# A change to a kernel

A Trainium2 kernel in raw Bass. Each change is traced through the code before it is run; then its result is given, and at the end why.

## The inputs

From the reference program:

~~~python
D_MODEL = 1024
BATCH = 1
SEQ = 256
DEPTH = 2
D_MLSTM = D_MODEL
N_MLSTM_HEADS = 4
MLSTM_HEAD_DIM = D_MLSTM // N_MLSTM_HEADS
D_CONV = D_MODEL
N_CONV_GROUPS = 8
D_MIX = D_MLSTM + D_CONV
D_IN_PROJ = 2 * D_MLSTM + 2 * D_CONV
MLSTM_CONV_K = 4
CONFORMER_CONV_K = 31
CHUNK = 128
D_FF = 4 * D_MODEL
N_ADA = 6
EPS = 1e-6
DEPTH_2 = 1
MEM_LEN = 256
RMS_EPS = 1e-6
NEG_INF = -1e30
FORCE = 1e6
POOL_WINDOWS = (2, 4, 8, 16)
POOL_GROUPS = len(POOL_WINDOWS)
POOL_GROUP_DIM = D_MODEL // 8
POOL_WIDTH = POOL_GROUPS * POOL_GROUP_DIM
NSA_HEADS = 16
NSA_KV_HEADS = 4
NSA_GROUP = NSA_HEADS // NSA_KV_HEADS
HEAD_DIM = 64
NSA_WIDTH = NSA_HEADS * HEAD_DIM
KV_WIDTH = NSA_KV_HEADS * HEAD_DIM
CMP_LEN = 32
CMP_STRIDE = 16
SEL_BLOCK = 64
N_SELECT = 16
WINDOW = 512
NSA_Q_BLOCK = 64
X_HEADS = 4
X_HEAD_DIM = 128
X_WIDTH = X_HEADS * X_HEAD_DIM
N_BUCKETS = 32
MAX_DISTANCE = 128
PEER_HEADS = 8
N_KEYS = 128
N_EXPERTS = N_KEYS * N_KEYS
PEER_QDIM = 256
PEER_HALF = PEER_QDIM // 2
def setup_inputs(seed=0):
    out = dict(first_inputs(seed))
    for name, value in second_inputs(seed + 1).items():
        if name != "x":
            out[name + "_2"] = value
    return out
def setup_inputs(seed=0):
    import zlib
    import numpy as np
    out = dict(_drawn_inputs(seed))
    spreads = {}
    factors = {'b_conv_m': 5.224,
     'g_mh': 3.716,
     'b_dw': 3.966,
     'g_cn': 2.967,
     'b_cn': 8.0,
     'pe_k_2': 64.0,
     'g_mem_2': 8.0,
     'g_ffn_2': 5.874,
     'rel_bias_2': 3.061,
     'pool_scale_2': 3.895}
    for name, (base, spread) in spreads.items():
        noise = np.random.default_rng([zlib.crc32(name.encode()), seed]).standard_normal(out[name].shape)
        drawn = base * np.exp(spread * noise) if base else spread * noise
        out[name] = __import__('jax').numpy.asarray(drawn.astype(out[name].dtype))
    for name, factor in factors.items():
        out[name] = (out[name] * factor).astype(out[name].dtype)
    return out
~~~

## The kernel

This version passes the check below. Parts that the changes do not touch are left out, as marked.

~~~python
from contextlib import ExitStack
import concourse.bass as bass
import numpy as np
from concourse import mybir
ALU = mybir.AluOpType
ACT = mybir.ActivationFunctionType
AX = mybir.AxisListType
F32 = mybir.dt.float32
U32 = mybir.dt.uint32
P = 128
T = 256
D = 1024
CT = D // P
DEPTH = 2
H = 4
# ... lines 16 to 19 left out
NEG = -1e30
EPS = 1e-6
SLOT = 2048
# ... lines 23 to 28 stand in the diff
B_CONV_M, G_MH, B_DW, G_CN, B_CN = 80, 88, 96, 104, 112
W_DW, W_CONV = 120, 368
NPC = 400
NH, G, R, HD = 16, 4, 4, 64
N_BUCKETS = 32
CMP_LEN, CMP_STRIDE = 32, 16
NCMP = (T - CMP_LEN) // CMP_STRIDE + 1
POOL_WINDOWS = (2, 4, 8, 16)
XH = 4
KV0, GN0, QX0, GM0 = 1536, 3072, 3120, 3632
PH, TOPK = 8, 16
# ... lines 40 to 102 left out
def lay_out(a):
    def cols(v):
        return v.reshape(-1, P).T
# ... lines 106 to 112 stand in the diff
    out["cols2"] = np.concatenate([cols(v) for v in (a["g_mix_2"][0], a["g_mem_2"][0], a["pool_scale_2"][0])], axis=1)
    out["pe_cols"] = np.stack([np.concatenate([a[n][0].T, a[n][0].T]) for n in ("pe_k_2", "pe_v_2")], axis=1)
    out["x_cols"] = by_partition(a["x"][0].T).reshape(P, CT, T)
# ... lines 116 to 148 left out
def build_program(nc, a, out):
    ctx = ExitStack()
    with ctx:
        def sb(name, shape, dt=F32):
            return ctx.enter_context(nc.sbuf_tensor(name, shape, dt))
        ring = sb("ring", [P, RING, SLOT])
        xT = sb("xT", [P, CT, T])
        hT = sb("hT", [P, CT, T])
        tmp = sb("tmp", [P, CT, T])
        region = sb("region", [P, 32768])
        at = 0
# ... lines 160 to 170 left out
        c_act = cut(1024)
# ... lines 172 to 184 left out
        bias_w = piece(16896, 512)
# ... lines 186 to 195 left out
        bias = [piece(26624, 2048).rearrange("p (h t) -> p h t", h=NH), piece(28672, 4096).rearrange("p (h t) -> p h t", h=NH)]
# ... lines 197 to 216 left out
        def small_piece(lo, n, rows=P):
            return small[0:rows, lo:lo + n]
        pc = sb("pc", [P, DEPTH, NPC])
        modc = sb("modc", [P, DEPTH, 48])
        mod_scale = sb("mod_scale", [P, DEPTH, 4, CT])
# ... lines 222 to 227 stand in the diff
        eps_col = sb("eps_col", [P, 1])
        causal = sb("causal", [P, 2, T])
        wpg = small_piece(1504, 512).rearrange("p (g d) -> p g d", g=4)
        pick = small_piece(2048, 1024, CT).rearrange("p (h q) -> p h q", h=CT)
        sums = sb("sums", [P, 16])
        x_sum, y_sum, xy_sum, yg_sum = (sums[:, 2 * k:2 * k + 2] for k in range(4))
        y_inv, x_inv, t_sum, x_pos = (sums[:, 2 * k:2 * k + 2] for k in range(4, 8))
        gates = small_piece(3328, 256, 2 * H)
        vrow = small_piece(0, 256, CT)
        to_row = sb("to_row", [P, CT, CT])
# ... lines 238 to 244 stand in the diff
        wlog = small_piece(0, 512).rearrange("p (s t) -> p s t", s=2)
        sT = small_piece(512, 512).rearrange("p (s t) -> p s t", s=2)
        en_b = small_piece(1024, 256)
        den = small_piece(1280, 256)
        pc2 = sb("pc2", [P, 20])
        pe_T = sb("pe_T", [P, 2, CMP_LEN])
# ... lines 251 to 259 left out
        rc = piece(19456 + 2048 + 2048 + 0, 1024).rearrange("p (g t) -> p g t", g=4)
        mstat = sb("mstat", [P, 2, 2])
# ... lines 262 to 272 left out
        gsum = sb("gsum", [P, 2 * PH])
# ... lines 274 to 279 left out
        ms = [ctx.enter_context(nc.psum_tensor(f"ms{i}", [P, 2, T], F32)) for i in range(2)]
        sems = {}
        def sem(name):
            if name not in sems:
                sems[name] = ctx.enter_context(nc.semaphore(name))
            return sems[name]
        ring_full = [sem(f"ring_full{i}") for i in range(RING)]
# ... lines 287 to 292 left out
        MERGE_BANKS, GATE_BANK, banks = [], None, 60 * DEPTH
# ... lines 294 to 296 left out
        GATE_BANK = banks
        banks += 6
        for (g, s), names in zip(UNITS, FILL):
# ... lines 300 to 310 left out
            banks += 1
        MERGE_BANKS += [(banks + k) % 2 for k in range(4)]
        block = ctx.enter_context(nc.Block())
# ... lines 314 to 337 stand in the diff
            sp.dma_start(g_fin, a["g_final_2"].partition_broadcast(P)).then_inc(sem("g_fin_in"), 16)
            sp.wait_ge(sem("u_used"), SLOTS)
            for s in range(2):
                sp.wait_ge(sem("out_ready"), s + 1)
                sp.dma_start(out[0, P * s:P * s + P, :], h_tok[:, s, :]).then_inc(sem("out_done"), 16)
            sp.wait_ge(sem("out_done"), 32)
        @block.gpsimd
        def _(pool):
# ... lines 346 to 363 left out
            nc.gpsimd.affine_select(out=has[:, :], in_=has[:, :], compare_op=ALU.is_ge, fill=0.0, base=-(CMP_LEN - 1),
# ... lines 365 to 371 stand in the diff
                pool.dma_start(ada_in[:, n % ADA_BUFS], a["ada_rest"][n]).then_inc(sem(f"ada_full{n % ADA_BUFS}"), 16)
            pool.wait_ge(sem("mod_kept"), 5)
            pool.dma_start(memtok, a["mem_2"][0].rearrange("(s p) d -> p s d", p=P)).then_inc(sem("mem_in"), 16)
            pool.wait_ge(sem("head_done"), H * DEPTH)
            pool.dma_start(onehot[0:N_BUCKETS, :], a["onehot"]).then_inc(sem("bias_in"), 16)
            pool.dma_start(rel[0:N_BUCKETS, :], a["rel_bias_2"]).then_inc(sem("bias_in"), 16)
# ... lines 378 to 385 stand in the diff
                n = P * (s + 1)
# ... lines 387 to 396 stand in the diff
# ... lines 397 to 413 left out
        def _(pe):
# ... lines 415 to 417 left out
            def take_bank(by="proj_drained", other=False):
                nonlocal bank
                if bank >= 2 and not other:
                    pe.wait_ge(sem(emptied_at[bank - 2][0]), emptied_at[bank - 2][1])
                emptied[by] += 1
                emptied_at.append((by, emptied[by]))
                bank += 1
                return pj[(bank - 1) % 2]
            def ring_slot(job):
                n = job_at[job]
                pe.wait_ge(ring_full[n % RING], full_at[n])
                return ring[:, n % RING, :]
# ... lines 430 to 435 left out
            def spread_x():
                nonlocal spreads
                spreads += 1
                pe.wait_ge(sem("x_diag_ready"), spreads)
                nc.tensor.matmul(ms[1][:, 0, :], ones[:, :], x_diag, start=True, stop=True).then_inc(sem("x_spread"), 1)
            def norm_pair(n):
# ... lines 442 to 447 left out
# ... lines 448 to 459 stand in the diff
                    i = nc.tensor.matmul(b[:, m, :], w[:, k, P * m:P * m + P], hT[:, k, :], start=(k == 0), stop=(k == CT - 1))
                if m == 1:
                    i.then_inc(sem("slot_used"), 1)
            def wide(name, l, js, first_wait=None):
                if first_wait is not None:
                    banks = [take_bank(), take_bank()]
                    ws = [ring_slot((name, l, j)).rearrange("p (k n) -> p k n", n=256) for j in js[:2]]
                    for k in range(CT):
                        pe.wait_ge(sem("h_ready"), first_wait + k + 1)
                        for w, b in zip(ws, banks):
                            for m in range(2):
                                i = nc.tensor.matmul(b[:, m, :], w[:, k, P * m:P * m + P], hT[:, k, :], start=(k == 0 and m == 0), stop=(k == CT - 1 and m == 1))
                            if k == CT - 1:
                                i.then_inc(sem("slot_used"), 1)
                    js = js[2:]
                for j in js:
# ... lines 476 to 486 stand in the diff
# ... lines 487 to 529 left out
                for h in range(H):
                    hn = l * H + h
# ... lines 532 to 580 left out
                        i.then_inc(sem("slot_used"), 1)
# ... lines 582 to 612 left out
                for j in range(16):
                    w = ring_slot(("w_ff2", l, j)).rearrange("p (k n) -> p k n", n=P)
                    if l == DEPTH - 1 and j == 4:
# ... lines 616 to 618 left out
                                i = nc.tensor.transpose(st[:, c, P * s:P * s + P], memtok[:, s, P * c:P * c + P], ident[:, :])
# ... lines 620 to 626 stand in the diff
                        kk = 16 * (j % 2) + k
                        i = nc.tensor.matmul(b[:, 0, :], w[:, k, :], U[:, kk, :], start=(kk == 0), stop=(kk == 31))
                    i.then_inc(sem("slot_used"), 1)
# ... lines 630 to 632 left out
            def columns(name, src, by="proj_drained", k_tiles=CT, tiles=(0, 1), last=True):
# ... lines 634 to 638 left out
                if last:
                    i.then_inc(sem("slot_used"), 1)
# ... lines 641 to 648 left out
                i.then_inc(sem("slot_used"), 1)
            firsts = [(second_slot(name).rearrange("p (k n) -> p k n", k=CT), take_bank()) for name in ("kcmp", "vcmp")]
            for k in range(CT):
                pe.wait_ge(sem("h_ready"), 4 * CT + k + 1)
# ... lines 653 to 656 left out
                        i.then_inc(sem("slot_used"), 1)
# ... lines 658 to 663 left out
                i.then_inc(sem("slot_used"), 1)
# ... lines 665 to 751 left out
            tokens("memv1", memT)
# ... lines 753 to 759 stand in the diff
                        for k in range(2):
                            i = nc.tensor.matmul(b[:, k, :], wpg[:, 2 * m + k, :], win[0][:, 2 * m + k, :], start=True, stop=True)
# ... lines 762 to 798 left out
                            i.then_inc(sem("slot_used"), 1)
                        else:
                            pe.wait_ge(sem("acc_made"), 2)
                            pe.sem_inc(sem("slot_used"), 1)
# ... lines 803 to 838 left out
                i.then_inc(sem("slot_used"), 1)
# ... lines 840 to 872 left out
        def _(act):
            steps = 0
            def link(i):
                nonlocal steps
                steps += 1
                i.then_inc(sem("act_step"), 1)
                act.wait_ge(sem("act_step"), steps)
# ... lines 880 to 886 stand in the diff
                act.wait_ge(sem("x_sum_kept"), stds)
                nc.scalar.activation(x_inv, x_pos, ACT.Sqrt, bias=eps_col[:, 0:1], scale=1.0 / D).then_inc(sem("x_std"), 1)
            def norm_pair(n):
                act.wait_ge(sem("sums_kept"), n + 1)
                nc.scalar.activation(y_inv, y_sum, ACT.Sqrt, bias=eps_col[:, 0:1], scale=1.0 / D).then_inc(sem("y_std"), 1)
# ... lines 892 to 897 left out
            nc.scalar.activation(c_act, c_act, ACT.Silu).then_inc(sem("c_ready"), 1)
            act.wait_ge(sem("x_in"), 16)
# ... lines 900 to 907 stand in the diff
                    act.wait_ge(sem("slot_used"), job_at[job] + 1)
# ... lines 909 to 916 left out
            def finish_h(l, shift):
                nonlocal h_tiles
                for c in range(CT):
                    h_tiles += 1
                    act.wait_ge(sem("h_scaled"), h_tiles)
                    nc.scalar.activation(hT[:, c, :], hT[:, c, :], ACT.Identity, bias=modc[:, l, shift + c:shift + c + 1]).then_inc(sem("h_ready"), 1)
            def drain_y(l, which, c, job, other=None):
                nonlocal bank
                n = 2 * l + which - 2
                act.wait_ge(sem("slot_used"), job_at[job] + 1)
                src = (other or pj[bank % 2])[:, 0, :]
                nc.scalar.activation(y[:, c, :], src, ACT.Copy, scale=mod_scale[:, l, which, c:c + 1]).then_inc(sem("y_kept"), 1)
# ... lines 929 to 934 left out
            def drain_u(l, js):
                for j in js:
# ... lines 937 to 942 stand in the diff
# ... lines 943 to 945 left out
                drain_u(l, W_IN_ORDER[10:12])
# ... lines 947 to 955 left out
                nc.scalar.activation(gates[:, :], ms[0][0:2 * H, 0, :], ACT.Identity, bias=bg[:, 0:1]).then_inc(sem("gates_kept"), 1)
# ... lines 957 to 961 left out
                nc.scalar.activation(fgr[:, 2, :], fgr[:, 1, :], ACT.Ln, bias=ones[0:H, 0:1]).then_inc(sem("softplus"), 1)
# ... lines 963 to 967 left out
                for h in range(H):
                    hn = l * H + h
# ... lines 970 to 988 left out
                for c in range(CT):
                    if c % 2 == 0:
                        act.wait_ge(sem("gn_scaled"), 4 * l + c // 2 + 1)
                    nc.scalar.activation(U[:, 16 + c, :], U[:, 16 + c, :], ACT.Silu, bias=pc[:, l, B_CN + c:B_CN + c + 1],
                                         scale=pc[:, l, G_CN + c:G_CN + c + 1]).then_inc(sem("mix_ready"), 1)
                for c in range(CT):
                    if c == 0:
                        act.wait_ge(sem("mod_kept"), 2 if l == 0 else 5)
# ... lines 997 to 999 left out
                for j in range(16):
                    link_dst = U[:, 2 * j:2 * j + 2, :]
                    act.wait_ge(sem("slot_used"), job_at[("w_ff1", l, j)] + 1)
# ... lines 1003 to 1005 left out
                if l == DEPTH - 1:
# ... lines 1007 to 1009 left out
                    nc.scalar.activation(mstat[:, 1, :], mstat[:, 0, :], ACT.Sqrt, bias=eps_col[:, 0:1], scale=1.0 / D).then_inc(sem("mem_std"), 1)
                act.wait_ge(sem("mod_kept"), 4 if l == 0 else 5)
                for c in range(CT):
# ... lines 1013 to 1023 stand in the diff
                act.wait_ge(sem("slot_used"), job_at[(name, 2, 0)] + 1)
# ... lines 1025 to 1028 left out
                return nc.scalar.activation(dst, src, func).then_inc(sem("proj_drained"), 1)
# ... lines 1030 to 1035 stand in the diff
            act.sem_inc(sem("cmpT_kept"), 1)
# ... lines 1037 to 1044 left out
            nc.scalar.activation(bgate[:, :, :].rearrange("p s n -> p (s n)"), pj[bank_of()][:, 0, 0:96], ACT.Sigmoid).then_inc(sem("proj_drained"), 1)
            bank += 1
            act.wait_ge(sem("cmp_made"), 1)
            nc.scalar.copy(cmp_rows, ms[1][0:2 * NCMP, 0, :]).then_inc(sem("cmp_kept"), 1)
# ... lines 1049 to 1051 left out
            nc.scalar.copy(cmpc[:, 1].rearrange("p g c -> p (g c)"), ms[1][:, 0, 32:32 + 2 * NCMP]).then_inc(sem("cmp_kept"), 1)
            drain2(qxT[:, 2:4, :], "qx1")
            act.wait_ge(sem("cmp_made"), 3)
            nc.scalar.copy(vc[:, :, :].rearrange("p g e -> p (g e)"), ms[1][0:NCMP, 1, :]).then_inc(sem("cmp_kept"), 1)
# ... lines 1056 to 1103 left out
            for u, (g, s) in enumerate(UNITS):
# ... lines 1105 to 1132 left out
                act.sem_inc(sem("o_kept"), 1)
            act.sem_inc(sem("attention_done"), 1)
# ... lines 1135 to 1137 left out
            def keep_query(j):
                nonlocal bank
                act.wait_ge(sem("slot_used"), job_at[(f"peer_q{j}", 2, 0)] + 1)
                nc.scalar.copy(qpT[:, 2 * j:2 * j + 2, :], pj[bank_of()][:, :, :]).then_inc(sem("qp_kept"), 1)
                act.wait_ge(sem("qp_kept"), j + 2)
                act.sem_inc(sem("proj_drained"), 1)
                bank += 1
            def keep_scores(j):
                act.wait_ge(sem("sub_scores"), j + 2)
                nc.scalar.copy(s_sb[:, j].rearrange("p c t -> p (c t)"), ms[j % 2][:, :, :].rearrange("p a t -> p (a t)")).then_inc(sem("sub_scores_kept"), 1)
# ... lines 1148 to 1154 stand in the diff
                    act.wait_ge(sem("hp_ready"), 2 * s + hf + 1)
                    act.sem_inc(sem("proj_drained"), 1)
                    bank += 1
                act.wait_ge(sem("x_turned"), 1)
                nc.scalar.copy(x_tok[:, s, :], acc[:, s, :]).then_inc(sem("x_tok_kept"), 1)
                act.wait_ge(sem("query0_made"), s + 1)
                nc.scalar.copy(qpT[:, 0:2, P * s:P * s + P], pj[bank_of()][:, :, 0:P]).then_inc(sem("qp_kept"), 1)
                act.wait_ge(sem("qp_kept"), s + 1)
                act.sem_inc(sem("proj_drained"), 1)
                bank += 1
                act.wait_ge(sem("sub_scores"), s + 1)
                nc.scalar.copy(s_sb[:, 0, 2 * s:2 * s + 2, :], ms[0][:, s, :].rearrange("p (q t) -> p q t", q=2)).then_inc(sem("sub_scores_kept"), 1)
            for j in range(1, AHEAD):
                keep_query(j)
                keep_scores(j)
# ... lines 1170 to 1176 stand in the diff
                for g, (first, size) in enumerate(GROUPS):
# ... lines 1178 to 1183 left out
                    for m in range(first, first + size):
                        if m >= NDIAG:
                            act.wait_ge(sem("v_used"), m - NDIAG + 1)
                        nc.scalar.activation(diag[:, m % NDIAG, :], ident[:, :], ACT.Copy, scale=wgt[:, u, m % TOPK:m % TOPK + 1]).then_inc(sem("diag_ready"), 1)
# ... lines 1188 to 1198 left out
        def _(dve):
            steps = 0
            invs = 0
# ... lines 1202 to 1206 left out
            def link(i):
                dve.wait_ge(sem("dve_step"), count(i))
# ... lines 1209 to 1218 stand in the diff
                    i = nc.vector.tensor_scalar(x_diag[:, P * s:P * s + P], ident[:, :], x_inv[:, s:s + 1], None, ALU.mult)
                i.then_inc(sem("x_diag_ready"), 1)
            def over_channels(t):
                return t.unsqueeze(1).broadcast_to([P, CT, T])
            def col(l, at, c):
# ... lines 1224 to 1235 stand in the diff
                for c in range(CT):
# ... lines 1237 to 1250 left out
            def norm_pair(n, then):
# ... lines 1252 to 1255 left out
                link_to(nc.vector.reciprocal(y_inv, y_inv), "y_inv_ready", n + 1)
                link(nc.vector.tensor_tensor(t_sum, yg_sum, y_inv, ALU.mult))
# ... lines 1258 to 1263 stand in the diff
                    return count(nc.vector.tensor_tensor(y[:, c, :], y[:, c, :], ms[0][:, 0, :], ALU.mult))
                scaled = [scale_y(0)]
                for c in range(CT):
                    dve.wait_ge(sem("dve_step"), scaled[c])
                    nc.vector.tensor_tensor(xT[:, c, :], xT[:, c, :], y[:, c, :], ALU.add).then_inc(sem("x_ready"), 1)
# ... lines 1269 to 1291 left out
            def short_conv(l):
                dve.wait_ge(sem("proj_drained"), 60 * l + 10)
                for h in range(H):
# ... lines 1295 to 1304 stand in the diff
                    dve.wait_ge(sem(f"ada_full{n % ADA_BUFS}"), 16 * (n // ADA_BUFS + 1))
                    for m in range(2):
                        ada_tile(ada_in[:, n % ADA_BUFS, m, :])
            def modulation(l, first, last_col, kinds):
                dve.wait_ge(sem("ada_used"), ADA_TILES * l + last_col)
                link(nc.vector.tensor_tensor(modc[:, l, first:last_col], mod_sum[:, ADA_TILES * l + first:ADA_TILES * l + last_col], pc[:, l, B_ADA + first:B_ADA + last_col], ALU.add))
                for n in kinds:
                    src, g, one = ((8, G_PRE_MIX, 1.0), (32, G_PRE_MLP, 1.0), (16, G_POST_MIX, 0.0), (40, G_POST_MLP, 0.0))[n]
                    i = nc.vector.scalar_tensor_tensor(mod_scale[:, l, n, :], modc[:, l, src:src + 8], one, pc[:, l, g:g + 8], ALU.add, ALU.mult)
# ... lines 1314 to 1343 stand in the diff
                link(nc.vector.tensor_tensor(lrow[:, 2, :], gates[0:H, :], lrow[:, 3, :], ALU.subtract))
                link(nc.vector.tensor_tensor_scan(lrow[:, 0, :], lrow[:, 2, :], zrow[:, :], 0.0, ALU.max, ALU.add))
                nc.vector.tensor_scalar(rows[:, 0, :], lrow[:, 0, :], -1.0, None, ALU.mult)
                nc.vector.tensor_tensor(lrow[:, 1, :], lrow[:, 3, :], lrow[:, 0, :], ALU.add).then_inc(sem("m_ready"), 1)
                dve.wait_ge(sem("rcol_kept"), l + 1)
                for h in range(H):
                    hn = l * H + h
                    dve.wait_ge(sem("en_kept"), hn + 1)
# ... lines 1352 to 1354 left out
                    dve.wait_ge(sem("w_ready"), hn + 1)
                    dve.wait_ge(sem("scores_made"), hn + 1)
# ... lines 1357 to 1368 stand in the diff
                        i = nc.vector.scalar_tensor_tensor(tmp[:, 2 * h + e, :], st[:, h, :], -1.0 / DH, tmp[:, 2 * h + e, :], ALU.mult, ALU.add)
                    i.then_inc(sem("hm_centred"), 1)
                dve.wait_ge(sem("var_std"), 2 * l + 1)
                nc.vector.reciprocal(vrow, vrow).then_inc(sem("var_inverse"), 1)
# ... lines 1373 to 1390 left out
                nc.vector.reciprocal(vrow, vrow).then_inc(sem("var_inverse"), 1)
# ... lines 1392 to 1405 left out
                if l == DEPTH - 1:
                    dve.wait_ge(sem("mem_std"), 1)
                    link(nc.vector.reciprocal(mstat[:, 1, :], mstat[:, 1, :]))
                    for t in range(2):
# ... lines 1410 to 1419 stand in the diff
                        src = cmpT[:, m, g, 16 * hf:16 * hf + 16 * NCMP].rearrange("p (c i) -> p c i", i=16)
                        i = nc.vector.tensor_tensor(blk[:, m, g, :, 16 * hf:16 * hf + 16], src,
                                                    pe_T[:, m, 16 * hf:16 * hf + 16].unsqueeze(1).broadcast_to([P, NCMP, 16]), ALU.add)
# ... lines 1423 to 1427 left out
            def merge(job, tiles, branch, how):
# ... lines 1429 to 1438 left out
                nc.vector.tensor_tensor(dst, dst, g, ALU.add).then_inc(sem("merge_drained"), 1)
# ... lines 1440 to 1482 left out
# ... lines 1483 to 1489 stand in the diff
                    nc.vector.tensor_copy(dst[:, k:4, 0:sh], src[:, k:4, 0:sh])
                    link(nc.vector.tensor_tensor(dst[:, k:4, sh:T], src[:, k:4, sh:T], src[:, k:4, 0:T - sh], ALU.add))
# ... lines 1492 to 1516 left out
            for j in range(2):
                for k in range(2):
                    done = ("half_slot", 2 + j + 1, MERGE_BANKS[8 + 2 * j + k]) if k == 0 else ("slot_used", job_at[(f"x_out{j}", 2, 0)] + 1, MERGE_BANKS[8 + 2 * j + k])
                    merge(done, 4 * j + 2 * k, 2, "more")
            dve.wait_ge(sem("merge_drained"), 12)
# ... lines 1522 to 1528 stand in the diff
                h, t = divmod(u, 2)
# ... lines 1530 to 1532 left out
            def retrieve_pairs(u):
# ... lines 1534 to 1540 left out
                dve.sem_inc(sem("best_ready"), 1)
            def retrieve_ids(u):
# ... lines 1543 to 1556 left out
                nc.vector.scalar_tensor_tensor(ids[:, TOPK * u:TOPK * u + TOPK], part[:, 0, lo:hi], float(P), part[:, 1, lo:hi],
                                               ALU.mult, ALU.add).then_inc(sem("ids_ready"), 1)
            for u in range(AHEAD):
                norm_tokens(u)
                retrieve_tops(u)
# ... lines 1562 to 1568 stand in the diff
                coming, at_slot = n // TOPK + AHEAD, n % TOPK
# ... lines 1570 to 1576 left out
                if n < SLOTS:
# ... lines 1578 to 1580 left out
                    nc.vector.tensor_tensor_reduce(row, row, h_tok[:, u % 2, :], 1.0, 0.0, ALU.mult, ALU.add, dots[:, u, k:k + 1]).then_inc(sem("u_used"), 1)
# ... lines 1582 to 1593 left out
def kernel(**inputs):
# ... lines 1595 to 1605 left out
    rcount = _np.stack([1.0 / _np.minimum(t + 1, w) for w in POOL_WINDOWS]).astype(_np.float32)
# ... lines 1607 to 1615 left out
~~~

## The check

Each version is built for the chip and then run in the instruction-level simulator with its race detector on. The run must end, and the outputs must be finite and agree with the reference within bounds. A version can fail by a data race, a semaphore race, a deadlock, NaN or inf, wrong values, a read of memory that it has not written, or a refusal by the build. The simulator fills memory that was never written with NaN and refuses most reads of bytes that still belong to an earlier tile. The race detector takes semaphore waits and drains, with what follows from them, as order. Queue order serves between TensorE's matmuls and transposes, except in the row-tile case below; on another engine it does not order a compute instruction's write after an earlier compute instruction's read, whatever the distance. It also counts as data races, when nothing orders them, two engines on one PSUM bank and 32-partition quadrant, reads included; two matmuls from different row tiles of one tiling mode into one bank and quadrant; and two Pool instructions in which different Q7 cores both read or both write the same 16 partitions, the cores being counted from each operand's start partition. A wait on an engine's compute instruction covers its earlier compute instructions. Most reads of SBUF or PSUM bytes last written under another tensor's name are refused, padding included.

## Change 1, to the kernel above

~~~diff
--- before.py
+++ after.py
@@ -23,6 +23,8 @@
 RING = 4
 ADA_TILES = 48
 ADA_FIRST = 16
+PAIRS = ADA_FIRST // 2
+EARLY = ["ada0", "x", "ada1", "cols", "ada2", "ring", "ada3", "ring", "ada4", "ada5", "ada6", "ada7", "ring", "ring"]
 ADA_BUFS = 4
 W_IN_ORDER = [8, 12, 9, 13, 10, 14, 0, 1, 2, 3, 11, 15, 4, 5, 6, 7]
 B_ADA, G_PRE_MIX, G_PRE_MLP, G_POST_MIX, G_POST_MLP = 0, 48, 56, 64, 72
@@ -106,7 +108,7 @@
     out = {}
     out["ring_w"] = np.stack([by_partition(job_columns(a, *j)) for j in weight_jobs()])
     ada = np.concatenate([a["w_ada"][l].T for l in range(DEPTH)]).reshape(DEPTH * ADA_TILES, P, D)
-    out["ada_first"] = ada[:ADA_FIRST].reshape(4, 4, P, D).transpose(0, 2, 1, 3)
+    out["ada_first"] = ada[:ADA_FIRST].reshape(2, PAIRS, P, D).transpose(1, 2, 0, 3)
     out["ada_rest"] = ada[ADA_FIRST:].reshape(-1, 2, P, D).transpose(0, 2, 1, 3)
     names = ("b_ada", "g_pre_mix", "g_pre_mlp", "g_post_mix", "g_post_mlp", "b_conv_m", "g_mh", "b_dw", "g_cn", "b_cn", "w_dw", "w_conv_m")
     out["cols"] = np.stack([np.concatenate([cols(a[n][l]) for n in names], axis=1) for l in range(DEPTH)], axis=1)
@@ -222,6 +224,7 @@
         mod_sum = sb("mod_sum", [P, DEPTH * ADA_TILES])
         wg = sb("wg", [P, 6, H * 2 * H])
         wvg = small_piece(1024, 2 * H * 2 * H)
+        x_rstd = small_piece(512, T)
         bg = sb("bg", [2 * H, 1])
         ident = sb("ident", [P, P])
         ones = sb("ones", [P, P])
@@ -238,7 +241,7 @@
         grow = wqkv.rearrange("p m c e -> p (m c e)")[0:H, 0:7 * T].rearrange("p (n t) -> p n t", t=T)
         fgr = grow[:, 0:3, :]
         lrow = grow[:, 3:7, :]
-        ada_first = region[:, 0:16384].rearrange("p (j m d) -> p j m d", j=4, d=D)
+        ada_first = region[:, 0:16384].rearrange("p (j m d) -> p j m d", j=PAIRS, d=D)
         zrow = small_piece(3072, 256, H)
         rows = small_piece(1536, 512, H).rearrange("p (s t) -> p s t", s=2)
         rcol = sb("rcol", [P, 2, H])
@@ -314,24 +317,35 @@
         @block.sync
         def _(sp):
             sp.dma_start(c_act, a["c"].partition_broadcast(P)).then_inc(sem("c_in"), 16)
-            sp.dma_start(xT[:, :, :], a["x_cols"]).then_inc(sem("x_in"), 16)
-            for j in range(4):
-                sp.dma_start(ada_first[:, j], a["ada_first"][j]).then_inc(sem(f"ada_first{j}"), 16)
-            sp.dma_start(pc[:, :, :], a["cols"]).then_inc(sem("params_in"), 16)
-            sp.dma_start(pc2[:, :], a["cols2"]).then_inc(sem("params_in"), 16)
-            sp.dma_start(pe_T[:, :, :], a["pe_cols"]).then_inc(sem("params_in"), 16)
+            n = 0
+            for what in EARLY:
+                if what == "x":
+                    sp.dma_start(xT[:, :, :], a["x_cols"]).then_inc(sem("x_in"), 16)
+                elif what == "cols":
+                    sp.dma_start(pc[:, :, :], a["cols"]).then_inc(sem("params_in"), 16)
+                elif what == "ring":
+                    sp.dma_start(ring[:, n, :], a["ring_w"][n]).then_inc(ring_full[n], 16)
+                    n += 1
+                else:
+                    j = int(what[3:])
+                    sp.dma_start(ada_first[:, j], a["ada_first"][j]).then_inc(sem(f"ada_first{j}"), 16)
+            sp.dma_start(pc2[:, :], a["cols2"]).then_inc(sem("params2_in"), 16)
+            sp.dma_start(pe_T[:, :, :], a["pe_cols"]).then_inc(sem("params2_in"), 16)
             def load_layer(l):
                 if l:
                     sp.wait_ge(sem("head_done"), H * l)
                 sp.dma_start(wqkv[:, :, :, :], a["wqkv"][l]).then_inc(sem("wqkv_in"), 16)
                 sp.dma_start(wg[:, :, :], a["wg"][l]).then_inc(sem("wg_in"), 16)
-                sp.wait_ge(sem("x_spread"), 2 * l + 1)
+                if l:
+                    sp.wait_ge(sem("x_spread"), 2 * l)
+                else:
+                    sp.wait_ge(sem("x_summed"), 2)
                 sp.dma_start(wvT, a["wvT"][l].rearrange("p (c d) -> p c d", d=DH)).then_inc(sem("wg_in"), 16)
                 sp.dma_start(bg[:, :], a["b_gates"][l].rearrange("(g o) -> g o", o=1)).then_inc(sem("wg_in"), 16)
             for n, (name, l, j) in enumerate(jobs):
                 if n >= RING:
                     sp.wait_ge(sem("slot_used"), n - RING + 1)
-                sp.dma_start(ring[:, n % RING, :], a["ring_w"][n]).then_inc(ring_full[n % RING], 16)
+                    sp.dma_start(ring[:, n % RING, :], a["ring_w"][n]).then_inc(ring_full[n % RING], 16)
                 if name == "w_in" and j == 3:
                     load_layer(l)
             sp.wait_ge(sem("slot_used"), len(jobs))
@@ -365,7 +379,7 @@
                                     pattern=[[0, 1]], channel_multiplier=1)
             nc.gpsimd.iota(iota16[:, :], pattern=[[1, TOPK]], base=0, channel_multiplier=0,
                            allow_small_or_imprecise_dtypes=True).then_inc(sem("pool_c"), 1)
-            pool.wait_ge(sem("ada_first3"), 16)
+            pool.wait_ge(sem(f"ada_first{PAIRS - 1}"), 16)
             for n in range((DEPTH * ADA_TILES - ADA_FIRST) // 2):
                 if n >= ADA_BUFS:
                     pool.wait_ge(sem("ada_used"), ADA_FIRST + 2 * (n - ADA_BUFS + 1))
@@ -378,8 +392,7 @@
             pool.wait_ge(sem("mix_ready"), DEPTH * CT)
             pool.dma_start(wgn[:, :, :], a["wgn"]).then_inc(sem("wgn_in"), 16)
             pool.dma_start(wcmp[0], a["wcmp"][0]).then_inc(sem("wcmp_in"), 16)
-            pool.wait_ge(sem("bias_masked"), 1)
-            pool.wait_ge(sem("bias_copied"), 1)
+            pool.wait_ge(sem("bias_rows"), 2)
             pool.dma_start(bias_dram.rearrange("p h u -> h p u"), bias_w[0:NH, :].unsqueeze(1).broadcast_to([NH, P, 512])).then_inc(sem("bias_out"), 16)
             pool.wait_ge(sem("bias_out"), 16)
             for s in range(2):
@@ -387,10 +400,10 @@
                 src = bass.AP(tensor=bias_dram.tensor, offset=255 - P * s, ap=[[NH * 512 - 1, P], [512, NH], [1, n]])
                 pool.dma_start(bias[s], src).then_inc(sem("toeplitz_in"), 16)
             pool.wait_ge(sem("memT_ready"), 1)
-            pool.dma_start(rc, a["rcount"].partition_broadcast(P)).then_inc(sem("rcount_in"), 16)
+            pool.dma_start(rc, a["rcount"].partition_broadcast(P)).then_inc(sem("pool_in"), 16)
             pool.wait_ge(sem("x_ready"), 2 * DEPTH * CT)
             pool.dma_start(wcmp[1], a["wcmp"][1]).then_inc(sem("wcmp_in"), 16)
-            pool.dma_start(wpg[:, :, :], a["wpg"]).then_inc(sem("wpg_in"), 16)
+            pool.dma_start(wpg[:, :, :], a["wpg"]).then_inc(sem("pool_in"), 16)
             pool.wait_ge(sem("pooled"), 1)
             pool.dma_start(g_ffn, a["g_ffn_2"].partition_broadcast(P)).then_inc(sem("g_ffn_in"), 16)
             pool.wait_ge(sem("attention_done"), 1)
@@ -448,12 +461,14 @@
                 nc.tensor.matmul(ms[0][:, 0, :], ones[:, :], y_diag, start=True, stop=True).then_inc(sem("y_spread"), 1)
                 spread_x()
             pe.wait_ge(sem("consts"), 1)
-            for s in range(2):
-                for c in range(CT):
-                    pe.wait_ge(sem("x_squared"), c + 1)
-                    i = nc.tensor.matmul(ms[0][:, 0, s:s + 1], tmp[:, c, P * s:P * s + P], ones[:, 0:1], start=(c == 0), stop=(c == CT - 1))
+            for c in range(CT):
+                pe.wait_ge(sem("x_squared"), c + 1)
+                i = nc.tensor.matmul(ms[1][:, 0, :], ones[:, :], tmp[:, c, :], start=(c == 0), stop=(c == CT - 1))
             i.then_inc(sem("x_summed"), 1)
-            spread_x()
+            for c in range(CT):
+                for s in range(2):
+                    i = nc.tensor.matmul(ms[0][:, 0, CT * s + c:CT * s + c + 1], tmp[:, c, P * s:P * s + P], ones[:, 0:1], start=True, stop=True)
+            i.then_inc(sem("x_summed"), 1)
             def wide_tile(job, m, b):
                 w = ring_slot(job).rearrange("p (k n) -> p k n", n=256)
                 for k in range(CT):
@@ -476,11 +491,29 @@
                     b = take_bank()
                     for m in range(2):
                         wide_tile((name, l, j), m, b)
+            def wide_first(js):
+                banks = [take_bank(), take_bank()]
+                def step(n, k):
+                    w = ring_slot(("w_in", 0, js[n])).rearrange("p (k n) -> p k n", n=256)
+                    for m in range(2):
+                        i = nc.tensor.matmul(banks[n][:, m, :], w[:, k, P * m:P * m + P], hT[:, k, :], start=(k == 0 and m == 0), stop=(k == CT - 1 and m == 1))
+                    if k == CT - 1:
+                        i.then_inc(sem("slot_used"), 1)
+                for k in range(CT):
+                    pe.wait_ge(sem("h_ready"), k + 1)
+                    step(0, k)
+                    for late in ((), (), (0, 1), (2, 3))[k] if k < 4 else (k,):
+                        step(1, late)
             for l in range(DEPTH):
-                wide("w_in", l, W_IN_ORDER[:10], 16 * l)
+                if l == 0:
+                    wide_first(W_IN_ORDER[:2])
+                    wide("w_in", l, W_IN_ORDER[2:10])
+                else:
+                    wide("w_in", l, W_IN_ORDER[:10], 16 * l)
                 pe.wait_ge(sem("wqkv_in"), 16 * (l + 1))
                 pe.wait_ge(sem("proj_drained"), bank)
                 pe.wait_ge(sem("wg_in"), 48 * (l + 1))
+                pe.wait_ge(sem("x_sum_kept"), 1)
                 for c in range(2 * H):
                     h, d = divmod(c, 2)
                     for e in range(2):
@@ -620,7 +653,7 @@
                         i.then_inc(sem("mem_turned"), 1)
                         pe.wait_ge(sem("bias_in"), 32)
                         nc.tensor.matmul(ms[1][0:NH, :, :].rearrange("p a t -> p (a t)"), rel[0:N_BUCKETS, :], onehot[0:N_BUCKETS, :],
-                                         start=True, stop=True).then_inc(sem("bias_made"), 1)
+                                         start=True, stop=True).then_inc(sem("mem_turned"), 1)
                     if j % 2 == 0:
                         b = take_bank()
                     for k in range(16):
@@ -753,7 +786,7 @@
             pe.wait_ge(sem("vx_kept"), 1)
             def fill(name):
                 if name == "mix":
-                    pe.wait_ge(sem("wpg_in"), 16)
+                    pe.wait_ge(sem("pool_in"), 32)
                     pe.wait_ge(sem("pooled"), 1)
                     for m in range(2):
                         b = take_bank()
@@ -880,7 +913,7 @@
             norms = 0
             bank = 0
             qkv = 0
-            stds = 0
+            stds = 1
             def std_x():
                 nonlocal stds
                 stds += 1
@@ -900,8 +933,10 @@
             for c in range(CT):
                 nc.scalar.activation(tmp[:, c, :], xT[:, c, :], ACT.Square).then_inc(sem("x_squared"), 1)
             act.wait_ge(sem("consts"), 1)
-            std_x()
-            act.wait_ge(sem("params_in"), 48)
+            nc.scalar.activation(gsum[:, 0:1], eps_col[:, :], ACT.Sqrt)
+            act.wait_ge(sem("x_summed"), 1)
+            nc.scalar.activation(x_rstd, ms[1][:, 0, :], ACT.Sqrt, bias=eps_col[:, 0:1], scale=1.0 / D).then_inc(sem("x_std"), 1)
+            act.wait_ge(sem("params_in"), 16)
             def drain(dst, func, n=2, job=None, other=None):
                 nonlocal bank, qkv
                 if job:
@@ -937,6 +972,8 @@
                     drain(U[:, 2 * j:2 * j + 2, :], ACT.Sigmoid if j >= 12 or 4 <= j < 8 else ACT.Copy, job=("w_in", l, j))
             for l in range(DEPTH):
                 finish_h(l, 0)
+                if l == 0:
+                    nc.scalar.activation(gsum[:, 0:1], eps_col[:, :], ACT.Sigmoid)
                 drain_u(l, W_IN_ORDER[:10])
                 act.wait_ge(sem("wvg_made"), l + 1)
                 nc.scalar.copy(wvg, ms[0][:, 0, 0:64]).then_inc(sem("wvg_kept"), 1)
@@ -1013,11 +1050,12 @@
                     drain_y(l, 3, c, ("w_ff2", l, 2 * c + 1))
                     if l == DEPTH - 1 and c == 1:
                         act.wait_ge(sem("mem_turned"), 1)
+                        act.wait_ge(sem("params2_in"), 32)
                         for m in range(CT):
                             i = nc.scalar.activation(memT[:, m, :], st[:, m, :], ACT.Copy, scale=pc2[:, G_MEM2 + m:G_MEM2 + m + 1])
                         i.then_inc(sem("memT_ready"), 1)
-                        act.wait_ge(sem("bias_made"), 1)
-                        nc.scalar.copy(bias_w[0:NH, 0:T], ms[1][0:NH, 0, :]).then_inc(sem("bias_copied"), 1)
+                        act.wait_ge(sem("mem_turned"), 2)
+                        nc.scalar.copy(bias_w[0:NH, 0:T], ms[1][0:NH, 0, :]).then_inc(sem("bias_rows"), 1)
                 norm_pair(2 * l + 1)
             def drain2(dst, name, func=ACT.Copy, shape=None):
                 nonlocal bank
@@ -1030,6 +1068,7 @@
             merged_banks = 0
             def bank_of():
                 return (bank + merged_banks) % 2
+            act.wait_ge(sem("params2_in"), 32)
             drain2(cmpT[:, 0], "kcmp")
             drain2(cmpT[:, 1], "vcmp")
             act.wait_ge(sem("proj_drained"), bank)
@@ -1148,7 +1187,7 @@
             for s in range(2):
                 act.wait_ge(sem("acc_made"), s + 1)
                 link(nc.scalar.activation(h_tok[:, s, :], acc[:, s, :], ACT.Square, accum_out=mstat[:, 0, s:s + 1]))
-                nc.scalar.activation(mstat[:, 1, s:s + 1], mstat[:, 0, s:s + 1], ACT.Sqrt, bias=eps_col[:, 0:1], scale=1.0 / D).then_inc(sem("tok_std"), 1)
+                nc.scalar.activation(mstat[:, 1, s:s + 1], mstat[:, 0, s:s + 1], ACT.Sqrt, bias=eps_col[:, 0:1], scale=1.0 / D).then_inc(sem("row_std"), 1)
                 for hf in range(2):
                     act.wait_ge(sem("tok_turned"), 2 * s + hf + 1)
                     nc.scalar.copy(hT[:, 4 * hf:4 * hf + 4, P * s:P * s + P], pj[bank_of()][:, :, :].rearrange("p a t -> p (a t)").rearrange("p (c t) -> p c t", t=P)).then_inc(sem("hp_ready"), 1)
@@ -1170,7 +1209,7 @@
             def final_std(s):
                 act.wait_ge(sem("v_used"), (2 * PH - 1 + s) * TOPK)
                 link(nc.scalar.activation(h_tok[:, s, :], acc[:, s, :], ACT.Square, accum_out=mstat[:, 0, s:s + 1]))
-                nc.scalar.activation(mstat[:, 1, s:s + 1], mstat[:, 0, s:s + 1], ACT.Sqrt, bias=eps_col[:, 0:1], scale=1.0 / D).then_inc(sem("last_std"), 1)
+                nc.scalar.activation(mstat[:, 1, s:s + 1], mstat[:, 0, s:s + 1], ACT.Sqrt, bias=eps_col[:, 0:1], scale=1.0 / D).then_inc(sem("row_std"), 1)
             for u in range(2 * PH):
                 act.wait_ge(sem("best_ready"), u + 1)
                 nc.scalar.activation(gate[:, u, :], gate[:, u, :], ACT.Exp, accum_out=gsum[:, u:u + 1]).then_inc(sem("gate_exp"), 1)
@@ -1209,10 +1248,11 @@
             def link_to(i, name, value):
                 i.then_inc(sem(name), 1)
                 dve.wait_ge(sem(name), value)
-            def invert_x():
+            def keep_x_sum():
                 nonlocal invs
                 invs += 1
                 link_to(nc.vector.tensor_scalar(x_pos, x_sum, 0.0, None, ALU.max), "x_sum_kept", invs)
+            def invert_x():
                 dve.wait_ge(sem("x_std"), invs)
                 link(nc.vector.reciprocal(x_inv, x_inv))
                 for s in range(2):
@@ -1224,12 +1264,12 @@
                 return pc[:, l, at + c:at + c + 1]
             def pre_norm(l, which, c):
                 if c == 0:
-                    dve.wait_ge(sem("x_spread"), 2 * l + which + 1)
+                    dve.wait_ge(sem("x_spread"), 2 * l + which)
                 nc.vector.scalar_tensor_tensor(hT[:, c, :], xT[:, c, :], mod_scale[:, l, which, c:c + 1], ms[1][:, 0, :],
                                                ALU.mult, ALU.mult).then_inc(sem("h_scaled"), 1)
             def gain_norm_mix(c):
                 if c == 0:
-                    dve.wait_ge(sem("x_spread"), 2 * DEPTH + 1)
+                    dve.wait_ge(sem("x_spread"), 2 * DEPTH)
                 nc.vector.scalar_tensor_tensor(hT[:, c, :], xT[:, c, :], pc2[:, G_MIX2 + c:G_MIX2 + c + 1], ms[1][:, 0, :],
                                                ALU.mult, ALU.mult).then_inc(sem("h_ready"), 1)
             def sum_pair(n, between=None):
@@ -1258,6 +1298,7 @@
                 link(nc.vector.scalar_tensor_tensor(t_sum, xy_sum, 2.0, t_sum, ALU.mult, ALU.add))
                 link(nc.vector.tensor_tensor(t_sum, t_sum, y_inv, ALU.mult))
                 link(nc.vector.tensor_tensor(x_sum, x_sum, t_sum, ALU.add))
+                keep_x_sum()
                 invert_x()
                 dve.wait_ge(sem("y_spread"), n + 1)
                 def scale_y(c):
@@ -1295,10 +1336,20 @@
                     for back in range(KM):
                         tap(l, xc, U[:, 0:8], KM, W_CONV, B_CONV_M, back, (2 * h, 2 * h + 1), "conv_m_ready" if back == KM - 1 else None)
             ada_at = 0
-            def ada_tile(w):
+            def ada_tile(w, at=None):
                 nonlocal ada_at
-                nc.vector.tensor_tensor_reduce(w, w, c_act, 1.0, 0.0, ALU.mult, ALU.add, mod_sum[:, ada_at:ada_at + 1]).then_inc(sem("ada_used"), 1)
+                at = ada_at if at is None else at
+                nc.vector.tensor_tensor_reduce(w, w, c_act, 1.0, 0.0, ALU.mult, ALU.add, mod_sum[:, at:at + 1]).then_inc(sem("ada_used"), 1)
                 ada_at += 1
+            def first_pair(j):
+                dve.wait_ge(sem(f"ada_first{j}"), 16)
+                for m in range(2):
+                    ada_tile(ada_first[:, j, m, :], PAIRS * m + j)
+            def first_h(c):
+                dve.wait_ge(sem("ada_used"), 2 * c + 2)
+                link(nc.vector.tensor_tensor(modc[:, 0, c:ADA_FIRST:PAIRS], mod_sum[:, c:ADA_FIRST:PAIRS], pc[:, 0, B_ADA + c:B_ADA + ADA_FIRST:PAIRS], ALU.add))
+                link(nc.vector.scalar_tensor_tensor(mod_scale[:, 0, 0, c:c + 1], modc[:, 0, PAIRS + c:PAIRS + c + 1], 1.0, col(0, G_PRE_MIX, c), ALU.add, ALU.mult))
+                nc.vector.scalar_tensor_tensor(hT[:, c, :], xT[:, c, :], mod_scale[:, 0, 0, c:c + 1], x_rstd, ALU.mult, ALU.mult).then_inc(sem("h_scaled"), 1)
             def ada_chunks(count_):
                 first = (ada_at - ADA_FIRST) // 2
                 for n in range(first, first + count_):
@@ -1314,30 +1365,31 @@
                 link(i)
                 dve.sem_inc(sem("mod_kept"), 1)
             dve.wait_ge(sem("c_ready"), 1)
-            for j in range(4):
-                dve.wait_ge(sem(f"ada_first{j}"), 16)
-                for m in range(4):
-                    ada_tile(ada_first[:, j, m, :])
-                if j == 0:
-                    dve.wait_ge(sem("x_summed"), 1)
-                    link(nc.vector.tensor_copy(x_sum, ms[0][:, 0, 0:2]))
-                    invert_x()
+            first_pair(0)
+            first_pair(1)
+            dve.wait_ge(sem("x_std"), 1)
+            link(nc.vector.reciprocal(x_rstd, x_rstd))
+            dve.wait_ge(sem("params_in"), 16)
+            dve.wait_ge(sem("x_in"), 16)
+            first_h(0)
+            first_h(1)
+            for c in range(2, CT):
+                first_pair(c)
+                first_h(c)
+            dve.wait_ge(sem("x_summed"), 2)
+            invs += 1
+            link_to(nc.vector.tensor_reduce(x_sum, ms[0][:, 0, 0:2 * CT].rearrange("p (s c) -> p s c", c=CT), AX.X, ALU.add), "x_sum_kept", invs)
             dve.wait_ge(sem("consts"), 1)
+            dve.sem_inc(sem("mod_kept"), 1)
             dve.wait_ge(sem("pool_c"), 6)
-            dve.wait_ge(sem("params_in"), 48)
-            dve.wait_ge(sem("x_in"), 16)
             for l in range(DEPTH):
-                if l == 0:
-                    modulation(0, 0, 16, (0,))
-                    for c in range(CT):
-                        pre_norm(0, 0, c)
-                    ada_chunks(4)
-                    modulation(0, 16, 24, (2,))
                 long_conv(l, 0)
                 long_conv(l, 1)
                 long_conv(l, 2)
                 short_conv(l)
                 long_conv(l, 3)
+                if l == 0:
+                    ada_chunks(2)
                 dve.wait_ge(sem("softplus"), l + 1)
                 link(nc.vector.scalar_tensor_tensor(lrow[:, 0, :], fgr[:, 0, :], 0.0, fgr[:, 2, :], ALU.min, ALU.subtract))
                 link(nc.vector.tensor_tensor_scan(lrow[:, 3, :], lrow[:, 0, :], zrow[:, :], 0.0, ALU.add, ALU.add))
@@ -1357,12 +1409,16 @@
                     for s in range(2):
                         i = nc.vector.scalar_tensor_tensor(sT[:, s, P * s:T], ms[1][:, s, P * s:T], DH ** -0.5, wlog[:, s, P * s:T], ALU.mult, ALU.mult)
                     i.then_inc(sem("s_ready"), 1)
+                    if hn < 2:
+                        ada_chunks(1)
                     dve.wait_ge(sem("num_made"), hn + 1)
                     link(nc.vector.tensor_scalar(den[:, :], st[:, 4, :], -1.0, None, ALU.mult))
                     link(nc.vector.tensor_tensor(den[:, :], den[:, :], st[:, 4, :], ALU.max))
                     link(nc.vector.tensor_tensor(den[:, :], den[:, :], en_b[:, :], ALU.max))
                     link(nc.vector.reciprocal(den[:, :], den[:, :]))
                     nc.vector.tensor_tensor(tmp[:, 2 * h:2 * h + 2, :], st[:, 6:8, :], den[:, :].unsqueeze(1).broadcast_to([P, 2, T]), ALU.mult).then_inc(sem("head_done"), 1)
+                if l == 0:
+                    modulation(0, 16, 24, (2,))
                 for h in range(H):
                     dve.wait_ge(sem("hm_summed"), H * l + (2 if h < 2 else 4))
                     for e in range(2):
@@ -1410,10 +1466,11 @@
                         i = nc.vector.tensor_scalar(memtok[:, t, :], memtok[:, t, :], mstat[:, 1, t:t + 1], None, ALU.mult)
                     i.then_inc(sem("mem_scaled"), 1)
                     dve.wait_ge(sem("bias_in"), 32)
-                    nc.vector.memset(bias_w[0:NH, T:512], NEG).then_inc(sem("bias_masked"), 1)
+                    nc.vector.memset(bias_w[0:NH, T:512], NEG).then_inc(sem("bias_rows"), 1)
                 sum_pair(2 * l + 1)
                 norm_pair(2 * l + 1, (lambda c: pre_norm(l + 1, 0, c)) if l + 1 < DEPTH else gain_norm_mix)
             dve.wait_ge(sem("cmpT_kept"), 1)
+            dve.wait_ge(sem("params2_in"), 32)
             for m in range(2):
                 for g in range(2):
                     for hf in range(2):
@@ -1483,7 +1540,7 @@
             def pool_windows():
                 dve.wait_ge(sem("pool_kept"), 1)
                 dve.wait_ge(sem("cmp_made"), 1)
-                dve.wait_ge(sem("rcount_in"), 16)
+                dve.wait_ge(sem("pool_in"), 32)
                 src = poolT
                 for k in range(4):
                     sh, dst = 1 << k, win[k % 2]
@@ -1522,7 +1579,7 @@
             acc = st.rearrange("p c t -> p (c t)").rearrange("p (s d) -> p s d", s=2)
             dve.wait_ge(sem("g_ffn_in"), 16)
             def norm_tokens(s):
-                dve.wait_ge(sem("tok_std"), s + 1)
+                dve.wait_ge(sem("row_std"), s + 1)
                 link(nc.vector.reciprocal(mstat[:, 1, s:s + 1], mstat[:, 1, s:s + 1]))
                 nc.vector.scalar_tensor_tensor(h_tok[:, s, :], acc[:, s, :], mstat[:, 1, s:s + 1], g_ffn, ALU.mult, ALU.mult).then_inc(sem("tok_ready"), 1)
             def retrieve_tops(u):
@@ -1562,7 +1619,7 @@
                 retrieve_pairs(u)
                 retrieve_ids(u)
             def final_norm(s):
-                dve.wait_ge(sem("last_std"), s + 1)
+                dve.wait_ge(sem("row_std"), s + 3)
                 link(nc.vector.reciprocal(mstat[:, 1, s:s + 1], mstat[:, 1, s:s + 1]))
                 nc.vector.scalar_tensor_tensor(h_tok[:, s, :], acc[:, s, :], mstat[:, 1, s:s + 1], g_fin, ALU.mult, ALU.mult).then_inc(sem("out_ready"), 1)
             for n in range(SLOTS + 1):
~~~

### Trace

**Step 1. Hunks in order.**
- Constants: `PAIRS` = 8 and the `EARLY` list.
- `ada_first` is repacked as 8 pairs in DRAM, and its region view becomes `j=8`.
- `x_rstd = small_piece(512, T)` is new, columns 512 to 767 of `small`.
- SP: early DMAs are reordered, four ring loads move ahead, `params_in` splits off `params2_in`, and the wait before `wvT` changes.
- Pool: waits on `ada_first7`; `bias_rows` replaces two semaphores; `pool_in` replaces `rcount_in` and `wpg_in`.
- PE: the first norm sums go to `ms[1][:,0,:]` and to 16 columns of `ms[0]`; `wide_first` and a wait on `x_sum_kept` are added; `mem_turned` absorbs `bias_made`.
- ACT: `stds = 1`, two dummy activations into `gsum[:,0:1]`, `x_rstd`, `params2_in` waits, `row_std`.
- DVE: `keep_x_sum`, shifted `x_spread` counts, `first_pair`, `first_h`, moved `ada_chunks` and `modulation`, merged waits.

**Step 2. The repacked first tiles.** `reshape(2, 8, P, D).transpose(1, 2, 0, 3)` puts tile 8m+j at [j, :, m, :]. `first_pair(j)` passes `PAIRS * m + j`, so pair 0 fills `mod_sum` columns 0 and 8, pair 3 fills 3 and 11, pair 7 fills 7 and 15. The view holds 8·2·1024 = 16384 elements, the same range as before. `ada_at` reaches 16, which is where `ada_chunks` starts counting.

**Step 3. `first_h`.** For c=0 the slice `c:16:8` is {0, 8}, for c=7 it is {7, 15}, and the `pc` slice matches with `B_ADA` = 0. It waits `ada_used` ≥ 2c+2: pairs 0 to c give exactly that. The two small ops go through `link`, so the per-partition scalar is not read stale, the hazard the Trainium skill describes in "VectorE: DVE Perf Modes". Its scale uses modc column 8+c, as kind 0 did; ACT adds modc column c after `h_scaled`. All operands start at partition 0. `pc` is covered by `params_in` 16 and `xT` by `x_in` 16, both waited before `first_h(0)`.

**Step 4. `x_rstd`.** ACT writes it after `x_summed` 1, increments `x_std` to 1; DVE waits 1, inverts it with `link`, then reads it eight times. It shares bytes with `sT` (512 to 1023). Does the first `sT` write, also on DVE, follow those reads by a semaphore? `h_scaled` leads to ACT, `h_ready`, PE, `slot_used`, ACT's drains, and `short_conv` waits `proj_drained` 10. That chain closes it. Both are views of `small`, so the tensor name is one.

**Step 5. PSUM of the first norm.** `ms[1][:,0,:]` accumulates ones by tmp over c with start at c=0: each partition gets the token sum. `ms[0]` gets columns 8s+c, each start and stop. Every start clears written-bits of the whole bank, but nothing accumulates there and the Trainium skill's page "PSUM — Partial Sum Buffer" says only bits are cleared, not data. While PE writes `ms[0]`, ACT reads `ms[1]`: each tensor is 2 KiB, one bank. DVE reads `ms[0]` after `x_summed` 2. The next printed `ms[0]` result is `ms[0][:, 0, 0:64]` for wvg, and PE waits `x_sum_kept` 1 ahead of it. `ms[1]` is rewritten only after PE has passed `h_ready`, which follows ACT's read. The reduce over the [P, 2, 8] view gives [P, 2] in fp32.

**Step 6. Counts of the x chain.** First reduce: `invs` = 1 and `x_sum_kept` = 1. In the first `norm_pair`, `keep_x_sum` makes both 2; ACT's `std_x` raises `stds` from 1 to 2 and waits 2, then `x_std` = 2; `invert_x` waits 2. PE's `spreads` is 1 there and meets the first `x_diag_ready`. `x_spread` is 1 after pair 0, so `pre_norm(0,1)` waits 1, `pre_norm(1,0)` waits 2, `gain_norm_mix` waits 4. `load_layer(1)` waits 2. All agree.

**Step 7. `wvT` at layer 0.** Where it lies is left out. The old wait followed PE's reads of `tmp` and `x_diag`; `x_diag` is no longer written early, and `x_summed` 2 covers every read of `tmp`. PE needs nothing from SP's later DMAs for it, so no cycle.

**Step 8. SP and the ring.** `EARLY` holds four "ring", so n = 0 to 3 load `ring_full[0..3]` once each, and the loop now loads only from n = 4 after `slot_used` 1.

**Step 9. `wide_first`.** k=0 and 1 run job 0 only; k=2 adds job 1 tiles 0, 1; k=3 adds 2, 3; k=4 to 7 adds k. Each tile has its `h_ready`. At k=7 job 0 increments `slot_used` first, then job 1. Each bank starts once, at k=0, m=0; m=1 finds clear bits and overwrites. The rest, `W_IN_ORDER[2:10]`, calls `take_bank`, waiting for drains that ACT issues after `finish_h`. Those drains wait on jobs that PE has already issued, jobs 0 and 1 for the first two.

**Step 10. Dummy activations.** Do the two writes to `gsum[:,0:1]` race? The Sqrt precedes the ACT instruction that raises `x_std`; DVE waits on it before `h_scaled`, and ACT waits `h_scaled` before the Sigmoid. The later `accum_out` follows many cross-engine waits. `eps_col` is covered by `consts`.

**Step 11. `params2_in`.** `gain_norm_mix` on DVE reads `pc2`, yet DVE's own wait on 32 stands after it. Is the DMA ordered? ACT waits `params2_in` 32 at layer 1, c==1, before its `y_kept` increments for c=2 to 7. DVE needs y for the pair's sums, whose wait is in left-out lines; but DVE's `x_std` wait in `norm_pair` is printed, and ACT raises it after that `params2_in` wait. Ordered by consequence. `pe_T` has a direct wait.

**Step 12. Moved chunks.** 2 after the long convs plus 1 at hn = 0 and 1 make 4, so `modulation(0, 16, 24)` finds 24. Buffers 0 to 3 load without `ada_used`, so no deadlock. `mod_kept` becomes 1 by the plain increment and 2 here; ACT first needs 2 at its layer 0 y drains, after the heads. In-place reads of `ada_first` are covered by `ada_used` 16 before the convs write.

**Step 13. Merged semaphores.** `mem_turned` 1 and 2 are both PE, in order. `bias_rows` 2 needs both ACT and DVE. `pool_in` 32 needs both DMAs in full; Pool issues `wpg` after `x_ready` 32, before it waits `pooled`, so DVE's new wait on `wpg` closes no loop. `row_std` gives 1, 2 for tokens, 3, 4 for the end, all from ACT.

**Step 14. Weighing.** No fault was found. The riskiest new access is the `pc2` read in `gain_norm_mix`, closed through ACT's `act.wait_ge(sem("params2_in"), 32)` ahead of its `x_std`; next is the `ms[0]` reuse, closed by `pe.wait_ge(sem("x_sum_kept"), 1)`. Left-out lines that touch `small` or old counts remain the doubt. The forecast is a pass.

Verdict before the run: it passes the check (chance of passing: 86 in 100).

### Result

The version passed the check. It also gave the right result on a Trainium2 chip.

## Why change 1 passed

A near version failed with a data race:

~~~text
PsumBankConflict: PSUM bank conflict (core 0): PE WRITE(ms0) and the earlier DVE READ(ms0) both use PSUM bank 6, partitions 0-31, and nothing orders them: the earlier instruction is DVE instruction #58 and engine PE is only synchronized with DVE instructions through #57.
Prior Instruction I-8998 : DVE TensorReduce wait:S[x_summed]>=2 out=[dt.float32@sums_set:[[16, 128], [1, 2]]] in=[dt.float32@ms0_set:[[512, 128], [8, 2], [1, 8]]] op=AluOpType.add axis=AxisListType.X  update:S[x_sum_kept]++1
[cut]
~~~

From that version to this one:

~~~diff
--- before.py
+++ after.py
@@ -514,4 +514,5 @@
                 pe.wait_ge(sem("proj_drained"), bank)
                 pe.wait_ge(sem("wg_in"), 48 * (l + 1))
+                pe.wait_ge(sem("x_sum_kept"), 1)
                 for c in range(2 * H):
                     h, d = divmod(c, 2)
~~~

The place most easily broken is the reuse of `ms[0]`. DVE reads it with `nc.vector.tensor_reduce(x_sum, ms[0][:, 0, 0:2 * CT]...`, which now comes after every `first_h`. Before the change, PE's initial `spread_x()` waited on `x_diag_ready`, which DVE raised only after copying `x_sum` out of `ms[0]`; that call is gone.

PE's other printed waits do not reach the reduce. `h_ready` and `proj_drained` lead back through ACT to `h_scaled`, raised before it; `wg_in` leads to SP's wait on `x_summed`, PE's own count. The reduce raises `x_sum_kept`, so `pe.wait_ge(sem("x_sum_kept"), 1)` orders PE's later writes after it.

The near version lacks that one line. Its message names the reduce, with `wait:S[x_summed]>=2` and `update:S[x_sum_kept]++1`, as DVE #58, and says PE is synchronized only through #57. The PE instruction is cut; it is likely a write in the `for c in range(2 * H)` loop, whose body is partly left out and whose result ACT reads as `ms[0][:, 0, 0:64]`.

The deciding rule is in the message and in the Trainium skill's PSUM page: two engines on one bank and quadrant must be ordered, reads included. The near version on a chip: not run.

The trace in hindsight. Step 5 decided it: it found DVE's read of `ms[0]` after `x_summed` 2, the later wvg result in the same bank, and the wait on `x_sum_kept` 1 between them. The near version shows that this wait is load-bearing. Step 14 put the `pc2` read first and this reuse second; the runs show only the second to be one line from a race. Step 7 rested on the left-out place of `wvT`, and step 11 named left-out wait lines but closed on the printed `x_std` wait. The pass settles, for the checker, the doubt about left-out users of `small` and old counts.

To carry over. When a change moves a PSUM read later on its engine or removes a round trip between engines, check that the next writer of that bank waits, directly or through a chain of waits, on a semaphore raised by that read itself or by a later compute instruction or drain of the reader, since waits on earlier instructions do not cover it.
